# A change to a kernel

A Trainium2 kernel in raw Bass. Each change is traced through the code before it is run; then its result is given, and at the end why.

## The inputs

From the reference program:

~~~python
D_MODEL = 1024
BATCH = 1
SEQ = 256
DEPTH = 2
CHUNK = 64
N_MIXERS = 2
N_A_LAYERS = (DEPTH + 1) // 2
N_B_LAYERS = DEPTH // 2
EPS = 1e-6
RET_HEADS = 4
RET_QK_DIM = D_MODEL // RET_HEADS
RET_V_DIM = 2 * RET_QK_DIM
RET_V_WIDTH = RET_HEADS * RET_V_DIM
RET_IN_WIDTH = 2 * D_MODEL + 2 * RET_V_WIDTH
ROPE_BASE = 10000.0
SGU_BLOCK = 128
SGU_GROUPS = 8
SGU_FFN = 6 * D_MODEL
SGU_HALF = SGU_FFN // 2
SGU_GROUP_DIM = SGU_HALF // SGU_GROUPS
PEER_HEADS = 8
PEER_NKEYS = 128
PEER_EXPERTS = PEER_NKEYS * PEER_NKEYS
PEER_KEY_DIM = 256
PEER_HALF = PEER_KEY_DIM // 2
PEER_TOPK = 16
PEER_TOKEN_BLOCK = 128
DEPTH_2 = 1
MEM_LEN = 256
ATT_WIDTH = D_MODEL // 2
HEAD_DIM = 64
N_ATT_HEADS = ATT_WIDTH // HEAD_DIM
CONV_WIDTH = D_MODEL - ATT_WIDTH
CONV_K = 3
DILATED_PATTERNS = ((128, 1), (512, 4), (2048, 16))
N_MEM_HEADS = 4
MEM_HEAD_DIM = D_MODEL // N_MEM_HEADS
D_FF = 4 * D_MODEL
NORM_EPS = 1e-6
NEG_INF = -1e30
IN_COLS = 3 * ATT_WIDTH + 3 * CONV_WIDTH
def setup_inputs(seed=0):
    out = dict(first_inputs(seed))
    for name, value in second_inputs(seed + 1).items():
        if name != "x":
            out[name + "_2"] = value
    return out
def setup_inputs(seed=0):
    import zlib
    import numpy as np
    out = dict(_drawn_inputs(seed))
    spreads = {}
    factors = {'sgu_b_in': 4.619,
     'sgu_ln_g': 4.043,
     'sgu_ln_b': 7.774,
     'g_mix_2': 3.757,
     'g_attn_out_2': 8.0,
     'g_conv_out_2': 8.0,
     'g_xattn_2': 8.0,
     'g_mem_2': 8.0,
     'g_mlp_2': 4.993,
     'g_final_2': 2.736}
    for name, (base, spread) in spreads.items():
        noise = np.random.default_rng([zlib.crc32(name.encode()), seed]).standard_normal(out[name].shape)
        drawn = base * np.exp(spread * noise) if base else spread * noise
        out[name] = __import__('jax').numpy.asarray(drawn.astype(out[name].dtype))
    for name, factor in factors.items():
        out[name] = (out[name] * factor).astype(out[name].dtype)
    return out
~~~

## The kernel

This version passes the check below. Parts that the changes do not touch are left out, as marked.

~~~python
import collections
from contextlib import ExitStack
import numpy as np
import concourse.bass as bass
from concourse import mybir
F32 = mybir.dt.float32
F32R = mybir.dt.float32r
BF16 = mybir.dt.bfloat16
I32 = mybir.dt.int32
U32 = mybir.dt.uint32
ALU = mybir.AluOpType
ACT = mybir.ActivationFunctionType
AX_X = mybir.AxisListType.X
P = 128
D = 1024
S = 256
TT = S // P
# ... lines 18 to 26 left out
PEER_HEADS = 8
TOPK = 16
NKEYS = 128
EXPERTS = NKEYS * NKEYS
PICKS = PEER_HEADS * TOPK
UNITS = TT * PEER_HEADS
# ... lines 33 to 43 left out
DIAGS = 4
# ... lines 45 to 78 left out
    at, before, held = [], [], {}
# ... lines 80 to 91 left out
MODS = [(0, 1), (0, 0), (1, 0), (1, 1), (0, 2), (0, 3), (0, 4), (0, 5), (1, 2), (1, 3), (1, 4), (1, 5)]
# ... lines 93 to 97 left out
    place, before, held = [], [], {}
# ... lines 99 to 119 left out
def small_in_order():
# ... lines 121 to 125 left out
    for l in range(2):
        hT = turned(1 + 2 * l)
        out += hT[:2] + (mods(7) if l == 0 else []) + hT[2:]
        out += [("scores", l, c, t) for c in range(4) for t in range(TT)]
# ... lines 130 to 142 left out
def two_blocks(nc, w, out):
# ... lines 144 to 171 left out
    with ExitStack() as ctx:
        def sb(name, shape, dt=F32):
            return ctx.enter_context(nc.sbuf_tensor(name, shape, dt))
        def sem(name):
            return ctx.enter_context(nc.semaphore(name))
# ... lines 177 to 217 left out
        p_s, p_qT, p_keysT = at("p_s", 4096, TT, 2048), at("p_qT", 18432, 2, 4, S), at("p_keysT", 20480, 16, P)
# ... lines 219 to 223 left out
        p_row, p_top, p_pos = at("p_row", 22528, 2, NKEYS), at("p_top", 22784, 2, TOPK), at("p_pos", 22816, 2, TOPK, dt=U32)
        p_posf = at("p_posf", 22848, 2, TOPK)
        p_cand, p_best, p_at = at("p_cand", 22880, TOPK, TOPK), at("p_best", 23136, TOPK), at("p_at", 23152, TOPK, dt=U32)
        p_ij, p_ijf, p_eq = at("p_ij", 23168, 2, TOPK, dt=U32), at("p_ijf", 23200, 2, TOPK), at("p_eq", 23232, 2, 256)
        p_i, p_ef, p_d, p_e = (at("p_i", 23744, 2, TOPK), at("p_ef", 23776, TOPK), at("p_d", 23792, TOPK),
                               at("p_e", 23808, TOPK))
        p_idx, p_gate = at("p_idx", 23824, PICKS, dt=I32), at("p_gate", 23952, PICKS)
        p_z, p_dot, p_act, p_w = at("p_z", 24080, 8), at("p_dot", 24088, DOTS), at("p_act", 24104, DOTS), at("p_w", 24120, DOTS)
        p_iota, p_diag = col[:, 49:65], at("p_diag", 24160, DIAGS, P)
# ... lines 233 to 255 left out
        part, ss_last = ms, hp[1][:, 0:TT]
# ... lines 257 to 265 left out
        small_ready = sem("small_ready")
# ... lines 267 to 273 left out
        c_ready, ones_ready = sem("c_ready"), sem("ones_ready")
        x_ready, root_ready, h_ready = sem("x_ready"), sem("root_ready"), sem("h_ready")
        first_in = [sem(f"first_in{k}") for k in range(KD)]
        first_bias_in, first_used = sem("first_bias_in"), sem("first_used")
        ada_in = {a: sem(f"ada_in_{a[0]}{a[1]}") for a in ada_rows}
        ada_used, bias_zero = sem("ada_used"), sem("bias_zero")
        mod_gain_in, mod_gain_used = sem("mod_gain_in"), sem("mod_gain_used")
        kv_ready, kv_taken, mem_gain_in = sem("kv_ready"), sem("kv_taken"), sem("mem_gain_in")
        rope_ang, rope_raw, rope_ready = sem("rope_ang"), sem("rope_raw"), sem("rope_ready")
        scores_ready = sem("scores_ready")
        y_sq, y_ms, y_root, yg_ready = sem("y_sq"), sem("y_ms"), sem("y_root"), sem("yg_ready")
# ... lines 285 to 290 stand in the diff
        sgu_in, ws_in, ws_zero, ln_in = sem("sgu_in"), sem("ws_in"), sem("ws_zero"), sem("ln_in")
        v_raw, v_gelu, v_ms, v_root, v_ready, v_gained = (sem(n) for n in ("v_raw", "v_gelu", "v_ms", "v_root", "v_ready", "v_gained"))
        us_ready, us_done = sem("us_ready"), sem("us_done")
        mem_in, hyb_in = sem("mem_in"), sem("hyb_in")
        att_ready, att_sq = sem("att_ready"), sem("att_sq")
        sq_ready, cms_ready, croot_ready, mcv_ready = sem("sq_ready"), sem("cms_ready"), sem("croot_ready"), sem("mcv_ready")
        smax_ready, e_ready, p_ready = sem("smax_ready"), sem("e_ready"), sem("p_ready")
        arow_ready = sem("arow_ready")
        relu_ready, a_ready, a_low = sem("relu_ready"), sem("a_ready"), sem("a_low")
        out_ready, out_done = sem("out_ready"), sem("out_done")
        dve_step, act_step, pool_step = sem("dve_step"), sem("act_step"), sem("pool_step")
        conv_in_ready = sem("conv_in_ready")
        def own(eng, step):
            count, pending = [0], {}
            def did(ins, signal=step, value=None):
                if signal is step:
                    count[0] += 1
                    value = count[0]
                ins.then_inc(signal, 1)
                pending[signal.name] = (signal, value)
            def settle():
                for signal, value in pending.values():
                    eng.wait_ge(signal, value)
# ... lines 314 to 326 left out
        def taken_small(name):
            i = SMALL[name]
            return small_taken[i % 2], i // 2 + 1
        def sum_of(name):
            return pair[SUM[name] % 3]
        def small_of(name):
            return small[SMALL[name] % 2]
# ... lines 334 to 360 left out
        def load_ada(eng, j):
            (l, part), k, old = MODS[2 + j // KD], j % KD, ADA_BEFORE[j]
# ... lines 363 to 370 left out
            eng.dma_start(ada_rows[ADA_AT[j]], w["ada_w"][l, k * P:(k + 1) * P, part * D:(part + 1) * D]).then_inc(ada_landed[j][0], 16)
        def mod_of(v):
            l, part = MODS[v]
            return mod[:, part // 3, part % 3, :]
# ... lines 375 to 380 left out
        def wait_mod(eng, v):
            for half in range(2):
                eng.wait_ge(*taken_small(("mod", v, half)))
        block = ctx.enter_context(nc.Block())
        bc = lambda ap, shape: ap.broadcast_to(shape)
# ... lines 386 to 407 left out
        def _(pool):
            def load_gain(dst, row, signal):
                pool.dma_start(dst, bc(row.rearrange("(a d) -> a d", a=1), [P, D])).then_inc(signal, 16)
            def gathers(l):
                for s in range(TT * PICKS):
                    if s == 0:
                        pool.wait_ge(first_idx_ready, l + 1)
                    elif s == TOPK // 2 or s % TOPK == 0:
                        pool.wait_ge(idx_ready, l * UNITS + s // TOPK + 1)
                    if s == OPEN_AT:
                        pool.wait_ge(small_ready, SMALL[("scores", l, 3, TT - 1)] + 1)
                        if l == 0:
                            pool.dma_start(s_wsT, w["ws_turned"]).then_inc(ws_in, 16)
                    if l == 1 and s == 2 * OPEN_AT:
                        load_gain(mix_gain, w["g_mix_2"], mix_gain_in)
                        pool.dma_start(b_mask, w["att_mask"]).then_inc(hyb_in, 16)
                        pool.dma_start(b_ga, bc(w["g_attn_out_2"].rearrange("(a d) -> a d", a=1), [P, 512])).then_inc(hyb_in, 16)
                    if l == 1 and s == PICKS + TOPK:
# ... lines 426 to 435 left out
            def convolution():
# ... lines 437 to 442 left out
                for tap in (1, 2):
# ... lines 444 to 447 left out
                    did(G.tensor_tensor(b_cv, b_cv, b_sq, ALU.add))
# ... lines 449 to 454 left out
            gain_rows = {v: w["norm_mix" if part == 1 else "norm_ffn"][l:l + 1] for v, (l, part) in enumerate(MODS) if part in (1, 4)}
            def load_gain_and_bias(v):
                l, part = MODS[v]
                if v in gain_rows:
# ... lines 459 to 461 left out
                    pool.dma_start(mod_gain, bc(gain_rows[v], [P, D])).then_inc(mod_gain_in, 16)
# ... lines 463 to 466 left out
                pool.dma_start(bias_row[0:1, :], w["ada_b"][l:l + 1, part * D:(part + 1) * D]).then_inc(bias_in, 16)
# ... lines 468 to 472 left out
            pool.dma_start(mod_gain, bc(gain_rows[0], [P, D])).then_inc(mod_gain_in, 16)
# ... lines 474 to 476 left out
            pool.dma_start(s_vbias, bc(w["sgu_b_in"][0:1, HALF:2 * HALF], [P, HALF])).then_inc(sgu_in, 16)
            pool.dma_start(s_bs.rearrange("p g i -> p (g i)"), bc(w["sgu_b_s"].rearrange("a g i -> a (g i)"), [P, GROUPS * P])).then_inc(sgu_in, 16)
            modulation_rows(range(8, 9))
            pool.wait_ge(v_gelu, 3)
            pool.dma_start(s_lng, bc(w["sgu_ln_g"], [P, HALF])).then_inc(ln_in, 16)
            pool.dma_start(s_lnb, bc(w["sgu_ln_b"], [P, HALF])).then_inc(ln_in, 16)
# ... lines 483 to 485 left out
            pool.dma_start(m_row_gain, bc(w["g_mem_2"].rearrange("(a d) -> a d", a=1), [P, D])).then_inc(mem_gain_in, 16)
# ... lines 487 to 495 left out
        def _(pe):
# ... lines 497 to 500 left out
            def open_small(name):
                i = SMALL[name]
                if i >= 2:
                    pe.wait_ge(small_taken[i % 2], i // 2)
# ... lines 505 to 560 left out
            def sum_mod(v):
# ... lines 562 to 567 left out
                for half in range(2):
                    name = ("mod", v, half)
                    open_small(name)
                    nc.tensor.matmul(small_of(name)[:, :], ones[:], rows[:, half * 512:(half + 1) * 512],
                                     start=True, stop=True).then_inc(small_ready, 1)
            def keep_running(name, count):
                open_small(name)
                for _ in range(count):
                    nc.tensor.matmul(small_of(name)[:, :].rearrange("p (a b) -> p a b", b=P), ident[:],
                                     ones[:].unsqueeze(1).broadcast_to([P, 4, P]), start=True, stop=True)
            def turn_group(n, h, t, g):
                pe.wait_ge(h_ready, h_count(n, t, g))
                name = ("hT", n, t, g)
                open_small(name)
                for k in range(4):
                    mm = nc.tensor.transpose(small_of(name)[:, k * P:(k + 1) * P],
                                             h[:, t, (4 * g + k) * P:(4 * g + k + 1) * P], ident[:])
                mm.then_inc(small_ready, 1)
# ... lines 586 to 591 left out
            def first_tile(n, name, mat, c, step):
                if step == 0:
                    open_sum(name)
                    for g in range(2):
                        pe.wait_ge(*taken_small(("hT", n, 0, g)))
                tile_product(sum_of(name), mat, c, step, step, hT, 0, step == 0, step == 1)
            def second_tile(n, name, mat, c):
                for step in range(2):
                    pe.wait_ge(*taken_small(("hT", n, 1, step)))
# ... lines 601 to 606 left out
            def parts_of_hT(n):
                def wait(kb):
                    for t in range(TT):
                        pe.wait_ge(*taken_small(("hT", n, t, kb)))
                return wait
            def wait_hT(n):
                for t in range(TT):
                    for g in range(2):
                        pe.wait_ge(*taken_small(("hT", n, t, g)))
            def retention():
# ... lines 617 to 622 left out
                for h in range(RET_HEADS):
# ... lines 624 to 627 left out
                    open_small(name)
                    sc = small_of(name)
# ... lines 630 to 634 left out
                    mm.then_inc(small_ready, 1)
# ... lines 636 to 650 left out
                def turn_head(h):
                    pe.wait_ge(yg_ready, h + 1)
                    for b in (2 * h, 2 * h + 1):
                        name = ("ygT", b)
                        open_small(name)
                        for q in range(4):
                            t, f = q % 2, 2 * b + q // 2
                            mm = nc.tensor.transpose(small_of(name)[:, q * P:(q + 1) * P], r_g[:, t, f * P:(f + 1) * P], ident[:])
                        mm.then_inc(small_ready, 1)
                def next_head(kb):
                    if kb + 1 < RET_HEADS:
                        turn_head(kb + 1)
                    for b in (2 * kb, 2 * kb + 1):
                        pe.wait_ge(*taken_small(("ygT", b)))
# ... lines 665 to 667 left out
            def peer(l):
# ... lines 669 to 673 left out
                def head_product(l, head):
                    name, mat = ("query", l, 0), ("query", l)
                    if head == 0:
                        open_sum(name)
                    for kb in range(2):
                        for t in range(TT):
                            pe.wait_ge(*taken_small(("hT", n, t, kb)))
                        high, low = split(first_block_of[mat + (0,)] + kb)
                        for nt in (2 * head, 2 * head + 1):
                            for k in range(BK):
                                kk = kb * BK + k
                                n_tile = slice(nt * P, (nt + 1) * P)
                                for j, (a, b) in enumerate(((high, hT[0]), (high, hT[1]), (low, hT[0]))):
                                    mm = nc.tensor.matmul(sum_of(name)[:, head, nt % 2 * S:(nt % 2 + 1) * S], a[:, k, n_tile], b[:, kk, :],
                                                          start=(kk == 0 and nt % 2 == 0 and j == 0), stop=(kk == KD - 1 and j == 2),
                                                          skip_group_check=True)
                        if head and kb == 0:
                            mm.then_inc(w_used, 1)
                    mm.then_inc(sum_ready if head else head_ready, 1)
# ... lines 693 to 705 stand in the diff
                    for t in range(TT):
                        name = ("scores", l, c, t)
                        open_small(name)
                        for q in range(4):
                            mm = nc.tensor.matmul(small_of(name)[:, q * P:(q + 1) * P], p_qT[:, c % 2, q, t * P:(t + 1) * P],
                                                  p_keysT[:, 4 * c + q, :], start=True, stop=True)
                        mm.then_inc(small_ready, 1)
                head_product(l, 0)
                head_scores(l, 0)
                head_product(l, 1)
                head_scores(l, 1)
                columns_product(("query", l, 1), ("query", l), 1, hT)
                scores(1)
                def between(s):
                    if s in (2, 10, 18, 26):
                        part = (2, 10, 18, 26).index(s)
                        c = 2 + part // 2
                        columns_product(("query", l, c), ("query", l), c, hT, parts=(part % 2,))
                    if s in (16, 32):
                        scores(1 + s // 16)
# ... lines 726 to 741 left out
                    j = s // TOPK - KV_UNIT
                    if l == 1 and s % TOPK == TOPK // 2 and 0 <= j < 8:
                        memory_block(j // 2, j % 2)
                for i in range(UNITS):
                    t, h = divmod(i, PEER_HEADS)
# ... lines 747 to 750 left out
                    for k in range(h * TOPK, (h + 1) * TOPK):
# ... lines 752 to 788 left out
            def sgu():
# ... lines 790 to 800 left out
                def mix(b):
                    name = ("mixed", b)
                    open_small(name)
                    for q in range(2):
                        f = 2 * b + q
                        for t in range(TT):
                            mm = nc.tensor.matmul(small_of(name)[:, q * S + t * P:q * S + (t + 1) * P],
                                                  s_v[:, t, f * P:(f + 1) * P], s_wsT[:, f // (CU // GROUPS), :],
                                                  start=True, stop=True)
                    mm.then_inc(small_ready, 1)
# ... lines 811 to 819 left out
            def softmax_turned(tag, h, blocks_of):
                name = (tag + "T", h)
                open_small(name)
                for q, src in enumerate(blocks_of):
                    mm = nc.tensor.transpose(small_of(name)[:, q * P:(q + 1) * P], src, ident[:])
                mm.then_inc(small_ready, 1)
            def hybrid():
# ... lines 827 to 842 left out
                def att_out(b):
                    for j in range(2):
                        pe.wait_ge(*taken_small(("attT", 2 * b + j)))
                    name = ("atto", b)
                    open_small(name)
                    for j in range(2):
                        h, pT = 2 * b + j, b_pT[b % 2][:, j, :]
                        o = [small_of(name)[:, (2 * t + j) * HD:(2 * t + j + 1) * HD] for t in range(TT)]
# ... lines 851 to 854 left out
                    mm.then_inc(small_ready, 1)
# ... lines 856 to 879 left out
                for t in range(TT):
                    pe.wait_ge(arow_ready, t + 1)
                    name = ("att_rows", t)
                    open_small(name)
                    for q in range(4):
                        mm = nc.tensor.transpose(small_of(name)[:, q * P:(q + 1) * P], b_att[:, t, q * P:(q + 1) * P], ident[:])
                    mm.then_inc(small_ready, 1)
                for t in range(TT):
                    pe.wait_ge(*taken_small(("att_rows", t)))
                def out_tile(c, kb, t):
                    return tile_product(sum_of(("w_out", c)), ("w_out",), c, kb, kb, b_mT, t, kb == 0, kb == 1)
                for c in range(2):
# ... lines 892 to 895 left out
                    if c == 0:
                        pe.wait_ge(sq_ready, 1)
                        open_small(("conv_sq",))
                        for q in range(4):
                            mm = nc.tensor.matmul(small_of(("conv_sq",))[:, 0:S], ones[:], b_sq[:, q, :], start=(q == 0), stop=(q == 3))
                        mm.then_inc(small_ready, 1)
# ... lines 902 to 909 left out
            def memory():
                def scores(h):
# ... lines 912 to 922 left out
                def attend(h):
                    pe.wait_ge(*taken_small(("mattT", h)))
                    name = ("matto", h)
                    open_small(name)
                    for e in range(2):
                        for m in range(2):
                            mm = nc.tensor.matmul(small_of(name)[:, e * S:(e + 1) * S],
                                                  m_v[:, m, h * S + e * P:h * S + (e + 1) * P], n_pT[:, h % 2, m, :],
                                                  start=(m == 0), stop=(m == 1))
                    mm.then_inc(small_ready, 1)
                def later_heads(kb):
# ... lines 934 to 939 left out
                    for h in (2, 3):
                        pe.wait_ge(*taken_small(("matto", h)))
                columns_product(("q_mem", 0), ("q_mem",), 0, hT, before=parts_of_hT(7), during=turn_late(7, b_h))
                pe.wait_ge(*taken_sum(("q_mem", 0)))
                scores(0)
                scores(1)
# ... lines 946 to 949 left out
                scores(2)
# ... lines 951 to 953 left out
                for h in range(2):
                    pe.wait_ge(*taken_small(("matto", h)))
# ... lines 956 to 979 left out
        def _(dve):
            did, settle = own(dve, dve_step)
            chose, chose_before = own(dve, choice_step)
# ... lines 983 to 992 left out
            def low_of(dst, high, full, name=None, signal=(dve_step, None)):
                lowered[0] += 1
                dve.wait_ge(t_high, lowered[0])
                did(V.tensor_tensor(dst, full, high.bitcast(F32), ALU.subtract), *(taken_small(name) if name else signal))
            def lows_hT(n, groups=ALL):
                for t, g in groups:
                    name = ("hT", n, t, g)
                    place = (slice(None), slice(4 * g, 4 * g + 4), slice(t * P, (t + 1) * P))
                    low_of(hT_low[place], hT_high[place], small_of(name)[:, :].rearrange("p (k t) -> p k t", t=P), name)
            ada_done = [0]
            def adas(count):
                for j in range(ada_done[0], ada_done[0] + count):
# ... lines 1005 to 1011 left out
                    if k == KD - 1 and v > 2:
                        dve.wait_ge(small_ready, SMALL[("mod", v - 1, 1)] + 1)
                    did(V.scalar_tensor_tensor(out=summed(v) if k == KD - 1 else rows, in0=rows, scalar=col[:, k:k + 1], in1=ada_rows[ADA_AT[j - 1]] if k else bias_row,
                                               op0=ALU.mult, op1=ALU.add), ada_used, j + 1)
# ... lines 1016 to 1021 left out
            def scale_row(v):
                scaled[0] += 1
                dve.wait_ge(mod_gain_in, 16 * scaled[0])
                for half in range(2):
                    name, part = ("mod", v, half), slice(half * 512, (half + 1) * 512)
                    dve.wait_ge(small_ready, SMALL[name] + 1)
                    did(V.scalar_tensor_tensor(out=mod_of(v)[:, part], in0=small_of(name)[:, :], scalar=1.0, in1=mod_gain[:, part],
                                               op0=ALU.add, op1=ALU.mult), *taken_small(name))
                settle()
                dve.sem_inc(mod_gain_used, 1)
            def norm(n, src, dst, scale, shift=None, shift_mod=None, begun=False):
# ... lines 1033 to 1047 left out
                for t, g in ALL:
# ... lines 1049 to 1051 left out
                    else:
                        ins = V.scalar_tensor_tensor(out=dst[:, t, half(g)], in0=dst[:, t, half(g)], scalar=rstd[:, t:t + 1], in1=shift[:, half(g)],
                                                     op0=ALU.mult, op1=ALU.add)
                    did(ins, h_ready, h_count(n, t, g))
            def finish_tile(n, t, h, shift):
# ... lines 1057 to 1061 left out
                for g in range(2):
                    did(V.scalar_tensor_tensor(out=h[:, t, half(g)], in0=h[:, t, half(g)], scalar=rstd[:, t:t + 1], in1=shift[:, half(g)],
                                               op0=ALU.mult, op1=ALU.add), h_ready, h_count(n, t, g))
            def first_half_scaled(h, scale):
                dve.sem_inc(x_half, 1)
                did(V.tensor_tensor(h[:, :, 0:512], x[:, :, 0:512], bc(scale[:, 0:512].unsqueeze(1), [P, TT, 512]), ALU.mult))
# ... lines 1068 to 1072 left out
            def last_product_and_norm(n, name, tmp, gate, h, scale, shift, shift_mod):
                wait_mod(dve, shift_mod)
                for t in range(TT):
# ... lines 1076 to 1080 left out
                    did(V.tensor_tensor(xc, xc, tmp[:, t, :], ALU.add))
# ... lines 1082 to 1087 left out
            def product_by_halves(n, name, g, scale):
                dve.wait_ge(sum_ready, SUM[name] + 1)
                for t in range(TT):
                    xc = x[:, t, half(g)]
                    did(V.tensor_tensor(xc, xc, sum_of(name)[:, t, :], ALU.add), *(taken_sum(name) if t else (dve_step, None)))
# ... lines 1093 to 1099 left out
            def add_product(name, c, tmp, gate=None):
# ... lines 1101 to 1103 left out
                if gate is None:
                    did(V.tensor_tensor(xc, xc, acc[:, :, :], ALU.add), *taken_sum(name))
                else:
                    did(V.tensor_tensor(tmp, acc[:, :, :], bc(gate[:, c * 512:(c + 1) * 512].unsqueeze(1), [P, TT, 512]), ALU.mult),
                        *taken_sum(name))
                    settle()
                    did(V.tensor_tensor(xc, xc, tmp, ALU.add))
                settle()
            def first_modulations():
                dve.wait_ge(c_ready, 1)
                dve.wait_ge(first_bias_in, 16)
                for k in range(KD):
# ... lines 1116 to 1119 left out
                    if k < KD - 1:
                        did(V.scalar_tensor_tensor(out=rows, in0=rows, scalar=col[:, k:k + 1], in1=before, op0=ALU.mult, op1=ALU.add),
                            first_used, k + 1)
                for v in range(2):
                    rows = first_rows[KD - 1][:, 1 - v, :]
                    did(V.scalar_tensor_tensor(out=rows, in0=rows, scalar=col[:, KD - 1:KD], in1=first_rows[KD - 2][:, 1 - v, :],
                                               op0=ALU.mult, op1=ALU.add), first_used, KD + v)
# ... lines 1127 to 1130 left out
                for t in range(TT):
# ... lines 1132 to 1137 left out
                    for g in range(2):
                        did(V.scalar_tensor_tensor(out=r_h[:, t, half(g)], in0=r_h[:, t, half(g)], scalar=rstd[:, t:t + 1], in1=mod[:, 0, 0, half(g)],
                                                   op0=ALU.mult, op1=ALU.add), h_ready, h_count(0, t, g))
# ... lines 1141 to 1144 left out
            def rotary_tables():
# ... lines 1146 to 1155 left out
                for part in (TWO_PI_1, TWO_PI_2, TWO_PI_3):
                    did(V.scalar_tensor_tensor(out=r_ang, in0=r_turn, scalar=-part, in1=r_ang, op0=ALU.mult, op1=ALU.add))
# ... lines 1158 to 1162 left out
                did(V.tensor_scalar(r_cos, r_turn, -2.0, 1.0, ALU.mult, ALU.add))
                settle()
            def rotate(c):
# ... lines 1166 to 1171 left out
                cs, sn = bc(r_cos.unsqueeze(1), both), bc(r_sin.unsqueeze(1), both)
# ... lines 1173 to 1181 left out
                did(V.tensor_tensor(d[:, :, 1, :], d[:, :, 1, :], tb, ALU.add), rope_ready, c + 1)
                settle()
            def retention():
# ... lines 1185 to 1193 left out
                for h in range(RET_HEADS):
                    name = ("ret_s", h)
                    dve.wait_ge(small_ready, SMALL[name] + 1)
                    did(V.tensor_tensor(r_sT[:, h, :], small_of(name)[:, 0:384], r_decay[:, h, :], ALU.mult),
                        *taken_small(name))
# ... lines 1199 to 1201 left out
                def yg_low(h):
                    for b in (2 * h, 2 * h + 1):
                        name = ("ygT", b)
                        low_of(r_ygT[1][:, 2 * b:2 * b + 2, :].rearrange("p f t -> p (f t)"),
                               r_ygT[0][:, 2 * b:2 * b + 2, :].rearrange("p f t -> p (f t)"), small_of(name)[:, :], name)
                for h in range(RET_HEADS):
                    dve.wait_ge(y_sq, 2 * (h + 1))
                    did(V.tensor_scalar(hs[:, 2:4], hs[:, 0:2], 1.0 / 512, EPS, ALU.mult, ALU.add), y_ms, h + 1)
# ... lines 1210 to 1232 left out
                lows(first_block_of[("ret_out", 1)] + 3)
                scale_row(MOD[0, 4])
                first_half_scaled(p_h, mod[:, 1, 1, :])
                last_product_and_norm(1, ("ret_out", 1), r_tmp, mod[:, 0, 2, :], p_h, mod[:, 1, 1, :], mod[:, 1, 0, :], MOD[0, 3])
            def choose(l, i, step):
                t, h = divmod(i, PEER_HEADS)
                unit = l * UNITS + i
                sq = [P, TOPK, TOPK]
                cand = p_cand.rearrange("p a b -> p (a b)")
                rows = [p_s[:, t, h * 256 + p * P:h * 256 + (p + 1) * P] for p in range(2)]
# ... lines 1243 to 1249 stand in the diff
                    for p in range(2):
                        chose(V.max_index(p_pos[:, p, 0:8], p_top[:, p, 0:8], rows[p]))
                elif step == 2:
                    for p in range(2):
                        chose(V.match_replace(p_row[:, p, :], p_top[:, p, 0:8], rows[p], LOWEST))
                elif step == 3:
                    for p in range(2):
                        chose(V.max(p_top[:, p, 8:16], p_row[:, p, :]))
                elif step == 4:
                    for p in range(2):
                        chose(V.max_index(p_pos[:, p, 8:16], p_top[:, p, 8:16], p_row[:, p, :]))
                elif step == 5:
                    chose(V.tensor_copy(p_posf, p_pos))
                    chose(V.tensor_tensor(p_cand, bc(p_top[:, 0, :].unsqueeze(2), sq), bc(p_top[:, 1, :].unsqueeze(1), sq), ALU.add))
                elif step == 6:
                    chose(V.max(p_best[:, 0:8], cand))
                elif step == 7:
                    chose(V.max_index(p_at[:, 0:8], p_best[:, 0:8], cand))
                elif step == 8:
                    chose(V.match_replace(cand, p_best[:, 0:8], cand, LOWEST))
                elif step == 9:
                    chose(V.max(p_best[:, 8:16], cand))
                elif step == 10:
                    chose(V.tensor_scalar(p_d, p_best, p_best[:, 0:1], None, ALU.subtract), best_ready, unit + 1)
                    chose(V.max_index(p_at[:, 8:16], p_best[:, 8:16], cand))
                elif step == 11:
                    chose(V.tensor_scalar(p_ij[:, 0, :], p_at, 4, None, ALU.logical_shift_right))
                    chose(V.tensor_scalar(p_ij[:, 1, :], p_at, 15, None, ALU.bitwise_and))
                elif step == 12:
                    chose(V.tensor_copy(p_ijf, p_ij))
                elif step == 13:
                    for p in range(2):
                        chose(V.tensor_tensor(eqs[p], bc(p_ijf[:, p, :].unsqueeze(2), sq), bc(p_iota.unsqueeze(1), sq), ALU.is_equal))
                    dve.wait_ge(exp_ready, unit + 1)
                    chose(V.tensor_reduce(p_z[:, 0:1], p_e, AX_X, ALU.add))
                elif step == 14:
                    for p in range(2):
                        chose(V.tensor_tensor(eqs[p], eqs[p], bc(p_posf[:, p, :].unsqueeze(1), sq), ALU.mult))
                    chose(V.reciprocal(p_z[:, 1:2], p_z[:, 0:1]))
                elif step == 15:
                    chose(V.tensor_reduce(p_i.rearrange("p a b -> p (a b)"), p_eq.rearrange("p a (b c) -> p (a b) c", c=TOPK), AX_X, ALU.add))
                    chose(V.tensor_scalar(p_gate[:, h * TOPK:(h + 1) * TOPK], p_e, p_z[:, 1:2], None, ALU.mult))
                    chose_before()
                    chose(V.tensor_scalar(p_ef, p_i[:, 0, :], float(NKEYS), float(l * EXPERTS), ALU.mult, ALU.add))
                    chose_before()
# ... lines 1295 to 1329 stand in the diff
                chose(V.reciprocal(p_z[:, 1:2], p_z[:, 0:1]))
                chose_before()
                chose(V.tensor_scalar(p_gate[:, 0:TOPK], p_e, p_z[:, 1:2], None, ALU.mult), gate_ready, l + 1)
            def dot(l, s):
                dve.wait_ge(*landed[l, s])
                n = l * TT * PICKS + s
                u = uv_rows[SLOT[l][s]][:, 0, :]
                V.tensor_tensor_reduce(out=u, in0=u, in1=p_h[:, s // PICKS, :], scale=1.0, scalar=0.0, op0=ALU.mult, op1=ALU.add,
                                       accum_out=p_dot[:, n % DOTS:n % DOTS + 1]).then_inc(dot_ready, 1)
            def peer(l):
                n = 1 + 2 * l
# ... lines 1341 to 1348 left out
                for i in range(UNITS):
# ... lines 1350 to 1352 left out
                    for k in range(TOPK):
                        dot(l, i * TOPK + k)
                        late = LEAD + 2
                        if i == 0 and k < STEPS // 2:
                            choose(l, 1, 2 * k)
                            choose(l, 1, 2 * k + 1)
                        if 0 < i < UNITS - 1 and k < late:
                            choose(l, i + 1, k + LEAD)
                        if i + 2 < UNITS and k >= late:
                            choose(l, i + 2, k - late)
                        s = i * TOPK + k
# ... lines 1364 to 1418 left out
            def add_experts(l, t):
# ... lines 1420 to 1424 left out
                did(V.tensor_tensor(x[:, t, :], x[:, t, :], p_tmp, ALU.add))
                settle()
            def us_low(b):
                high = s_us[0][:, 2 * b:2 * b + 2, :].rearrange("p f (t i) -> p t f i", i=P)
                us = s_t[:, 4 + 2 * (b % 2):6 + 2 * (b % 2), :].rearrange("p f (t i) -> p t f i", i=P)
                low_of(s_us[1][:, :, 2 * b:2 * b + 2, :], high, us, signal=(us_done, b + 1))
            def sgu():
# ... lines 1432 to 1436 left out
                for c in range(6):
# ... lines 1438 to 1443 left out
                    did(V.tensor_tensor(vc, sum_of(name)[:, :, :], bc(s_vbias[:, c * BN:(c + 1) * BN].unsqueeze(1), [P, TT, BN]), ALU.add),
# ... lines 1445 to 1449 left out
                for c in range(6):
                    lows_and_adas(first_block_of[("sgu_u", c)] + 2, (1, 1) if c < 5 else (1,))
                    if c == 0:
# ... lines 1453 to 1457 left out
                        did(V.tensor_scalar(ms[:], s_mean[:, :, 1], 1.0, EPS, ALU.mult, ALU.add), v_ms, 1)
# ... lines 1459 to 1463 left out
                    if c < 4:
                        t = c % 2
                        centre = c < 2
                        did(V.scalar_tensor_tensor(out=s_v[:, t, :], in0=s_v[:, t, :], scalar=s_mean[:, t, 0:1] if centre else rstd[:, t:t + 1],
                                                   in1=s_lng if centre else s_lnb, op0=ALU.subtract if centre else ALU.mult,
                                                   op1=ALU.mult if centre else ALU.add), *((v_gained, t + 1) if centre else (v_ready, t + 1)))
                for b in range(CU // 2):
                    name = ("mixed", b)
                    dve.wait_ge(small_ready, SMALL[name] + 1)
                    for q in range(2):
                        g = (2 * b + q) // (CU // GROUPS)
                        did(V.tensor_tensor(s_t[:, 2 * (b % 2) + q, :].rearrange("p (t i) -> p t i", i=P),
                                            small_of(name)[:, q * S:(q + 1) * S].rearrange("p (t i) -> p t i", i=P),
                                            bc(s_bs[:, g, :].unsqueeze(1), [P, TT, P]), ALU.add),
                            *((dve_step, None) if q == 0 else taken_small(name)))
# ... lines 1479 to 1499 left out
            def hybrid():
                def att_max(b):
                    name, stat = ("att", b), b_stat[:, b % 2]
                    dve.wait_ge(sum_ready, SUM[name] + 1)
                    for t in range(TT):
                        part, keys = slice(t * P, t * P + (t + 1) * P), (t + 1) * P
                        did(V.tensor_tensor(b_e[:, b % 2, :, part], sum_of(name)[:, :, t * S:t * S + keys],
                                            bc(b_mask[:, part].unsqueeze(1), [P, 2, keys]), ALU.add), *(taken_sum(name) if t else (dve_step, None)))
                    settle()
                    for t in range(TT):
                        did(V.tensor_reduce(stat[:, 0, 2 * t:2 * t + 2], b_e[:, b % 2, :, t * P:t * P + (t + 1) * P], AX_X, ALU.max))
# ... lines 1511 to 1517 left out
                def att_take(b):
                    name, split_heads = ("atto", b), dict(t=TT, j=2)
                    dve.wait_ge(small_ready, SMALL[name] + 1)
                    did(V.tensor_tensor(b_att[:, :, b * P:(b + 1) * P].rearrange("p t (j e) -> p t j e", j=2),
                                        small_of(name)[:, 0:2 * P].rearrange("p (t j e) -> p t j e", **split_heads),
                                        bc(b_stat[:, b % 2, 3, :].rearrange("p (t j) -> p t j", **split_heads).unsqueeze(3), [P, TT, 2, HD]), ALU.mult),
                        *taken_small(name))
# ... lines 1525 to 1557 left out
                did(V.tensor_scalar(ms[:], hs[:, 0:2], 1.0 / 512, EPS, ALU.mult, ALU.add))
# ... lines 1559 to 1566 left out
                for t in range(TT):
                    name = ("att_rows", t)
                    low_of(b_mT[1][:, 0:4, t * P:(t + 1) * P], b_mT[0][:, 0:4, t * P:(t + 1) * P],
                           small_of(name)[:, :].rearrange("p (k t) -> p k t", t=P), name)
                lows(out_first + 2)
                name = ("conv_sq",)
                dve.wait_ge(small_ready, SMALL[name] + 1)
                did(V.tensor_scalar(b_rs, small_of(name)[:, 0:S], 1.0 / 512, EPS, ALU.mult, ALU.add), *taken_small(name))
# ... lines 1575 to 1592 left out
            def memory():
# ... lines 1594 to 1601 left out
                def head_max(h):
                    name, hm = ("matt", h), hp[h % 2]
                    dve.wait_ge(sum_ready, SUM[name] + 1)
                    did(V.tensor_reduce(hm[:, 0:2], sum_of(name)[:, :, 0:S], AX_X, ALU.max))
# ... lines 1606 to 1617 left out
                for h in range(0, MEM_HEADS, 2):
# ... lines 1619 to 1626 left out
                    for g in (h, h + 1):
                        name = ("matto", g)
                        low_of(n_oT[1][:, 2 * g:2 * g + 2, :].rearrange("p e t -> p (e t)"),
                               n_oT[0][:, 2 * g:2 * g + 2, :].rearrange("p e t -> p (e t)"), small_of(name)[:, :], name)
# ... lines 1631 to 1638 left out
            def mlp():
                for c in range(8):
                    lows(block_after(("up",), c))
                    if c == 0:
                        dve.wait_ge(root_ready, norm_count(8, 1))
                        did(V.tensor_scalar(ms[:], ss[:], 1.0 / D, EPS, ALU.mult, ALU.add))
# ... lines 1645 to 1652 left out
                def add_scaled(c, t):
                    name, xc = ("down", c), x[:, t, half(c)]
                    did(V.scalar_tensor_tensor(out=xc, in0=sum_of(name)[:, t, :], scalar=rstd[:, t:t + 1], in1=xc, op0=ALU.mult, op1=ALU.add),
# ... lines 1656 to 1690 left out
        def _(act):
# ... lines 1692 to 1719 left out
            def first_half_root(n):
# ... lines 1721 to 1724 left out
                did(A.activation(part[:], ss[:], ACT.Identity, scale=1.0 / D, bias=eps[:, 0:1]))
                settle()
            def last_half_root(n, t):
# ... lines 1728 to 1730 left out
                did(A.activation(root[:, one], ss_last[:, one], ACT.Sqrt, scale=1.0 / D, bias=part[:, one]), root_ready, norm_count(n, t))
# ... lines 1732 to 1746 left out
            def take_hT(n, groups=ALL):
                for t, g in groups:
                    name = ("hT", n, t, g)
                    act.wait_ge(small_ready, SMALL[name] + 1)
                    high_of(hT_high[:, 4 * g:4 * g + 4, t * P:(t + 1) * P],
                            small_of(name)[:, :].rearrange("p (k t) -> p k t", t=P))
            def take_small(name, dst, src):
                act.wait_ge(small_ready, SMALL[name] + 1)
                did(A.activation(dst, src, ACT.Copy), *taken_small(name))
# ... lines 1756 to 1760 left out
            def take_mod(v):
                for half in range(2):
                    name = ("mod", v, half)
                    take_small(name, mod_of(v)[:, half * 512:(half + 1) * 512], small_of(name)[:, :])
            def retention():
# ... lines 1766 to 1783 left out
                def yg_high(h):
                    for b in (2 * h, 2 * h + 1):
                        act.wait_ge(small_ready, SMALL[("ygT", b)] + 1)
                        high_of(r_ygT[0][:, 2 * b:2 * b + 2, :].rearrange("p f t -> p (f t)"), small_of(("ygT", b))[:, :])
# ... lines 1788 to 1809 left out
                last_half_root(1, 0)
                take_hT(1, ((0, 0), (0, 1)))
                last_half_root(1, 1)
                take_mod(7)
            def load_keys(l):
                act.dma_start(p_keysT, w["keys_turned"][l]).then_inc(keys_in, 16)
            def peer(l):
                n = 1 + 2 * l
                take_hT(n, ((1, 0), (1, 1)))
                def exponentials(i):
                    act.wait_ge(best_ready, l * UNITS + i + 1)
# ... lines 1821 to 1829 stand in the diff
                        take_small(name, p_s[:, t, c * 512:(c + 1) * 512], small_of(name)[:, :])
                first = query_first[l]
# ... lines 1832 to 1842 stand in the diff
                highs(first + 4)
                take_query(1)
                take_scores(1)
                for i in range(UNITS):
                    if l == 1 and i in (5, 7, 9, 11):
                        c = (i - KV_UNIT) // 2 - 1
                        act.wait_ge(kv_ready, c + 1)
                        dst = columns(m_kT[:, 4 * c:4 * c + 4, :]) if c < 2 else m_v[:, :, (c - 2) * 512:(c - 1) * 512]
                        did(A.activation(dst, pair[kv_pair][:, :, :], ACT.Copy), kv_taken, c + 1)
                    for k in range(TOPK):
                        s = i * TOPK + k
# ... lines 1854 to 1865 left out
                        if k == (6 if i == 0 else 4) and i + 1 < UNITS:
# ... lines 1867 to 1871 left out
                        if s in (18, 34):
                            take_scores(2 + s // 34)
# ... lines 1874 to 1934 left out
            def hybrid():
# ... lines 1936 to 1943 left out
                def take_turned(b):
                    for j in range(2):
                        name = ("attT", 2 * b + j)
                        take_small(name, b_pT[b % 2][:, j, :], small_of(name)[:, 0:384])
# ... lines 1948 to 1974 left out
                for t in range(TT):
                    act.wait_ge(small_ready, SMALL[("att_rows", t)] + 1)
                    high_of(b_mT[0][:, 0:4, t * P:(t + 1) * P], small_of(("att_rows", t))[:, :].rearrange("p (k t) -> p k t", t=P))
# ... lines 1978 to 1984 left out
            def memory():
# ... lines 1986 to 1988 left out
                def exponentials(h):
                    act.wait_ge(smax_ready, ATT_PAIRS + h + 1)
                    if h >= 2:
                        act.wait_ge(*taken_small(("mattT", h - 2)))
# ... lines 1993 to 1995 left out
                def turned_and_out(h):
                    for g in (h, h + 1):
                        take_small(("mattT", g), n_pT[:, g % 2, :, :].rearrange("p m t -> p (m t)"), small_of(("mattT", g))[:, :])
                    for g in (h, h + 1):
                        act.wait_ge(small_ready, SMALL[("matto", g)] + 1)
                        high_of(n_oT[0][:, 2 * g:2 * g + 2, :].rearrange("p e t -> p (e t)"), small_of(("matto", g))[:, :])
# ... lines 2002 to 2037 left out
            act.dma_start(r_pos, bc(w["positions"], [P, S])).then_inc(rope_in, 16)
# ... lines 2039 to 2054 left out
def shape_constants():
# ... lines 2056 to 2071 left out
    return {"ident": np.eye(P, dtype=f), "decay": decay, "att_mask": fold(mask),
            "inv_freq": inv_freq, "iota": np.tile(np.arange(TOPK, dtype=f), (P, 1))}
# ... lines 2074 to 2105 left out
~~~

## The check

Each version is built for the chip and then run in the instruction-level simulator with its race detector on. The run must end, and the outputs must be finite and agree with the reference within bounds. A version can fail by a data race, a semaphore race, a deadlock, NaN or inf, wrong values, a read of memory that it has not written, or a refusal by the build. The simulator fills memory that was never written with NaN and refuses most reads of bytes that still belong to an earlier tile.

## Change 1, to the kernel above

~~~diff
--- before.py
+++ after.py
@@ -285,6 +285,7 @@
         keys_in = sem("keys_in")
         best_ready, exp_ready, idx_ready = sem("best_ready"), sem("exp_ready"), sem("idx_ready")
         first_idx_ready, gate_ready = sem("first_idx_ready"), sem("gate_ready")
+        first_scores, first_found = sem("first_scores"), sem("first_found")
         uv_in = [sem(f"uv_in{i}") for i in range(ROW_SLOTS)]
         dot_ready, diag_ready, uv_used = sem("dot_ready"), sem("diag_ready"), sem("uv_used")
         choice_step = sem("choice_step")
@@ -693,13 +694,20 @@
                 def head_scores(l, head):
                     pe.wait_ge(keys_in, 16 * (l + 1))
                     pe.wait_ge(head_taken, l + 1) if head == 0 else pe.wait_ge(*taken_sum(("query", l, 0)))
-                    name = ("scores", l, 0, head)
-                    open_small(name)
-                    for q in range(4):
-                        t, part = divmod(q, 2)
-                        mm = nc.tensor.matmul(small_of(name)[:, q * P:(q + 1) * P], p_qT[:, 0, 2 * head + part, t * P:(t + 1) * P],
-                                              p_keysT[:, 2 * head + part, :], start=True, stop=True)
-                    mm.then_inc(small_ready, 1)
+                    if head:
+                        pe.wait_ge(first_found, l + 1)
+                    for t in range(TT):
+                        name = ("scores", l, 0, t)
+                        if head == 0:
+                            open_small(name)
+                        for part in range(2):
+                            q = 2 * head + part
+                            mm = nc.tensor.matmul(small_of(name)[:, q * P:(q + 1) * P], p_qT[:, 0, q, t * P:(t + 1) * P],
+                                                  p_keysT[:, q, :], start=True, stop=True)
+                        if head:
+                            mm.then_inc(small_ready, 1)
+                        elif t == 0:
+                            mm.then_inc(first_scores, 1)
                 def scores(c):
                     pe.wait_ge(keys_in, 16 * (l + 1))
                     pe.wait_ge(*taken_sum(("query", l, c)))
@@ -1243,7 +1251,7 @@
                 eqs = [p_eq[:, p, :].rearrange("p (a b) -> p a b", b=TOPK) for p in range(2)]
                 chose_before()
                 if step == 0:
-                    dve.wait_ge(*taken_small(("scores", l, h // 2, t if h > 1 else h)))
+                    dve.wait_ge(*taken_small(("scores", l, h // 2, t)))
                     for p in range(2):
                         chose(V.max(p_top[:, p, 0:8], rows[p]))
                 elif step == 1:
@@ -1295,35 +1303,50 @@
                     chose(V.tensor_tensor(p_idx[:, h * TOPK:(h + 1) * TOPK], p_ef, p_i[:, 1, :], ALU.add), idx_ready, unit + 1)
             def choose_first(l):
                 h8 = TOPK // 2
-                cand = p_cand.rearrange("p a b -> p (a b)")
+                name = ("scores", l, 0, 0)
+                raw = [small_of(name)[:, p * P:(p + 1) * P] for p in range(2)]
+                cand8 = p_cand.rearrange("p a b -> p (a b)")[:, 0:h8 * h8]
                 eq4 = p_eq.rearrange("p a (b c) -> p a b c", c=TOPK)
-                def rows_of(part, *signal):
-                    sq = [P, h8, TOPK]
+                def rows_of(part, width, *signal):
+                    sq = [P, h8, width]
                     picks = slice(part * h8, (part + 1) * h8)
-                    chose(V.tensor_scalar(p_ij[:, 0, picks], p_at[:, picks], 4, None, ALU.logical_shift_right))
-                    chose(V.tensor_scalar(p_ij[:, 1, picks], p_at[:, picks], 15, None, ALU.bitwise_and))
+                    chose(V.tensor_scalar(p_ij[:, 0, picks], p_at[:, picks], width.bit_length() - 1, None, ALU.logical_shift_right))
+                    chose(V.tensor_scalar(p_ij[:, 1, picks], p_at[:, picks], width - 1, None, ALU.bitwise_and))
                     chose_before()
                     chose(V.tensor_copy(p_ijf[:, :, picks], p_ij[:, :, picks]))
                     chose_before()
                     for p in range(2):
-                        chose(V.tensor_tensor(eq4[:, p, picks, :], bc(p_ijf[:, p, picks].unsqueeze(2), sq), bc(p_iota.unsqueeze(1), sq), ALU.is_equal))
+                        chose(V.tensor_tensor(eq4[:, p, picks, 0:width], bc(p_ijf[:, p, picks].unsqueeze(2), sq), bc(p_iota[:, 0:width].unsqueeze(1), sq), ALU.is_equal))
                     chose_before()
                     for p in range(2):
-                        chose(V.tensor_tensor(eq4[:, p, picks, :], eq4[:, p, picks, :], bc(p_posf[:, p, :].unsqueeze(1), sq), ALU.mult))
+                        chose(V.tensor_tensor(eq4[:, p, picks, 0:width], eq4[:, p, picks, 0:width], bc(p_posf[:, p, 0:width].unsqueeze(1), sq), ALU.mult))
                     chose_before()
-                    chose(V.tensor_reduce(p_i[:, :, picks], eq4[:, :, picks, :], AX_X, ALU.add))
+                    chose(V.tensor_reduce(p_i[:, :, picks], eq4[:, :, picks, 0:width], AX_X, ALU.add))
                     chose_before()
                     chose(V.tensor_scalar(p_ef[:, picks], p_i[:, 0, picks], float(NKEYS), float(l * EXPERTS), ALU.mult, ALU.add))
                     chose_before()
                     chose(V.tensor_tensor(p_idx[:, picks], p_ef[:, picks], p_i[:, 1, picks], ALU.add), *signal)
-                for step in range(8):
+                dve.wait_ge(first_scores, l + 1)
+                for p in range(2):
+                    chose(V.max(p_top[:, p, 0:8], raw[p]))
+                chose_before()
+                for p in range(2):
+                    chose(V.max_index(p_pos[:, p, 0:8], p_top[:, p, 0:8], raw[p]), *((first_found, l + 1) if p else ()))
+                chose_before()
+                chose(V.tensor_copy(p_posf[:, :, 0:h8], p_pos[:, :, 0:h8]))
+                chose(V.tensor_tensor(cand8.rearrange("p (a b) -> p a b", b=h8), bc(p_top[:, 0, 0:h8].unsqueeze(2), [P, h8, h8]),
+                                      bc(p_top[:, 1, 0:h8].unsqueeze(1), [P, h8, h8]), ALU.add))
+                chose_before()
+                chose(V.max(p_best[:, 0:8], cand8))
+                chose_before()
+                chose(V.max_index(p_at[:, 0:8], p_best[:, 0:8], cand8))
+                chose_before()
+                rows_of(0, h8, first_idx_ready, l + 1)
+                dve.wait_ge(*taken_small(name))
+                for step in (2, 3, 4, 5, 6, 8, 9, 10):
                     choose(l, 0, step)
                 chose_before()
-                rows_of(0, first_idx_ready, l + 1)
-                for step in range(8, 11):
-                    choose(l, 0, step)
-                chose_before()
-                rows_of(1, idx_ready, l * UNITS + 1)
+                rows_of(1, TOPK, idx_ready, l * UNITS + 1)
                 dve.wait_ge(exp_ready, l * UNITS + 1)
                 chose(V.tensor_reduce(p_z[:, 0:1], p_e, AX_X, ALU.add))
                 chose_before()
@@ -1821,9 +1844,6 @@
                     did(A.activation(p_e, p_d, ACT.Exp), exp_ready, l * UNITS + i + 1)
                 def take_query(c):
                     take_sum(("query", l, c), columns(p_qT[:, c % 2]))
-                def take_head_scores(head):
-                    name = ("scores", l, 0, head)
-                    take_small(name, p_s[:, :, head * S:(head + 1) * S], small_of(name)[:, :].rearrange("p (t k) -> p t k", t=TT))
                 def take_scores(c):
                     for t in range(TT):
                         name = ("scores", l, c, t)
@@ -1832,11 +1852,10 @@
                 highs(first + 3)
                 act.wait_ge(head_ready, l + 1)
                 did(A.activation(p_qT[:, 0, 0:2, :].rearrange("p a t -> p (a t)"), sum_of(("query", l, 0))[:, 0, :], ACT.Copy), head_taken, l + 1)
-                take_head_scores(0)
                 act.wait_ge(sum_ready, SUM[("query", l, 0)] + 1)
                 did(A.activation(p_qT[:, 0, 2:4, :].rearrange("p a t -> p (a t)"), sum_of(("query", l, 0))[:, 1, :], ACT.Copy),
                     *taken_sum(("query", l, 0)))
-                take_head_scores(1)
+                take_scores(0)
                 exponentials(0)
                 if l == 1:
                     norm_root(6, m_h)
~~~

### Trace

**1. Inventory, in diff order.**
- Semaphores: `first_scores` and `first_found` are added.
- PE `head_scores`: both tiles `("scores", l, 0, t)` are opened at head 0. Each call writes columns q = 2·head+part of both tiles. `first_scores` rises at head 0, t = 0; `small_ready` rises twice at head 1.
- DVE `choose`, step 0: the awaited name changes to `("scores", l, h // 2, t)`.
- DVE `choose_first`: it reads the PSUM tile as `raw`, works on an 8×8 `cand8`, and gives `rows_of` a `width`. It then runs steps 2, 3, 4, 5, 6, 8, 9, 10.
- ACT: `take_head_scores` is removed, and `take_scores(0)` follows the second copy into `p_qT`.

**2. Do the two open tiles share a buffer or break the ring?** `small_in_order` appends `("scores", l, c, t) for c in range(4) for t in range(TT)`, so the two names are neighbours i and i+1. `small[SMALL[name] % 2]` therefore gives two different buffers. Before them come the hT tiles and, for l = 0, `mods(7)`. `open_small` waits `small_taken[i % 2] >= i // 2` for each. Nothing printed opens a tile between the two heads: `head_product(l, 1)` writes `sum_of` only. At head 1 no opening is needed, since PE still owns both buffers.

**3. Counts of `small_ready`.** Before, each head raised it once, for names i and i+1. Now head 1 raises it at t = 0 and at t = 1, also for i and i+1 in that order. ACT's `take_scores(0)` waits `SMALL[name] + 1` for each. The count stays in step for `scores(1)` and later.

**4. Column layout.** Tile t holds q at `q*P`. ACT copies 512 columns to `p_s[:, t, 0:512]`. `choose` reads `h * 256 + p * P`: for h = 1, p = 0 that is column 256, which is q = 2. The head-1 operand `p_qT[:, 0, q, ...]` with q = 2, 3 comes from the second copy, and PE waits `taken_sum(("query", l, 0))` for it. Head 0 uses q = 0, 1, covered by `head_taken`. The layout is right.

**5. Can PE write bank A while DVE reads `raw`?** After raising `first_scores`, PE writes tile t = 1, the other buffer, and then `sum_of`. Its next write to A follows `pe.wait_ge(first_found, l + 1)`. That increment sits on the p = 1 `max_index`, the last of four raw reads; the two `max` reads were settled by `chose_before()`, and the p = 0 `max_index` precedes it on DVE's queue, which the Trainium skill's PSUM page calls strict FIFO. ACT reads A only after head 1's `small_ready`, hence after `first_found`. No two engines meet in the bank.

**6. Does head 1's `start=True` spoil columns 0–255?** The Trainium skill's PSUM page states that `first_mm` clears the bits of the bank and leaves the data. No group accumulates across these matmuls: each has `start=True, stop=True`. Columns 0–255 keep their head-0 values for ACT's copy.

**7. Is there a wait cycle?** PE at `head_scores(l, 1)` needs DVE's `first_found`. DVE needs `first_scores`, raised before `head_product(l, 1)`. Next, DVE waits `taken_small(name)`, which needs ACT, which needs `small_ready` from head 1, which needs `first_found` (already raised) and `taken_sum`. ACT raises `taken_sum` before `take_scores(0)`, waiting only on `sum_ready`. No cycle appears.

Could DVE stall ahead of `choose_first` on something now later? Lines 1341–1348 are left out. ACT's `highs(first + 4)` already stood behind `exponentials(0)`, which needs `best_ready` from `choose_first`; DVE could not have needed it earlier. `highs(first + 3)` precedes `head_ready` on ACT. The `w_used` increment of head 1, kb = 0 and its `sum_ready` come before PE's new wait. The only ACT work that newly depends on DVE is the copy of the scores.

**8. Removed wait at the start of `choose_first`.** DVE now writes `p_top`, `p_pos` and the rest after `first_scores`, not after ACT's copy. Does that lose an ordering with earlier users of those bytes? PE raised `first_scores` after waiting `head_taken`, so it carries ACT's progress to that point. The old copy added only itself. `p_s` is first read at step 2, after `dve.wait_ge(*taken_small(name))`, so the moved read is covered.

**9. The 8×8 arithmetic.** The eight greatest sums lie within the top eight of each list. `cand8` is 64 values, all written. `max_index` gives 0..63; width 8 gives shift 8.bit_length() − 1 = 3 and mask 7. Width 16 gives shift 4 and mask 15, as before. `eq4[:, p, picks, 0:8]` is [P, 8, 8] and matches `sq`; `p_posf[:, p, 0:8]` is copied first; the reduce takes [P, 2, 8, 8] to [P, 2, 8].

**10. The second half.** Step 2 reads `p_s` and writes it with the top eight replaced to `p_row`; steps 3 and 4 find ranks 8–15 in `p_row`. `p_top[0:8]` came from PSUM and is matched in ACT's fp32 copy. Could the copy alter bits? Both are fp32 and the function is Copy, an identity, so values match. Step 5 rewrites all of `p_posf` and `p_cand`; each `choose` opens with `chose_before()`, which orders it behind the reads of `cand8`. Step 6 finds the same eight maxima, and step 8 strikes them out. Step 7 would rewrite `p_at[0:8]`, which nobody reads now: `rows_of(1, TOPK, ...)` uses picks 8..15, filled by step 10.

**11. Signals and operand legality.** `first_idx_ready` goes up once per layer with l+1 and `idx_ready` once for unit 0; `first_found` and `first_scores` reach 1 and then 2. Pending entries for `choice_step` and `first_found` are both waited on by `chose_before`. `max` and `max_index` take one PSUM tensor each, fp32, within VectorE's limit; the other operand is SBUF.

**12. Step 0 name.** Unit 1 (t = 0, h = 1) waits `(l, 0, 0)`, whose copy now includes columns 256–511. Unit 8 (t = 1, h = 0) waits `(l, 0, 1)`. Both names hold the rows read.

**13. Weighing.** The riskiest new access is DVE's direct read of a PSUM tile that PE later writes again; `pe.wait_ge(first_found, l + 1)` closes it. The remaining doubt is the omitted DVE lines before `choose_first`. The forecast is that the version should pass.

Verdict before the run: it passes the check (chance of passing: 83 in 100).

### Result

The version passed the check. It also gave the right result on a Trainium2 chip.

## Why change 1 passed

A near version failed with a data race:

~~~text
PsumBankConflict: PSUM bank conflict (core 0): PE WRITE(small0) and the earlier DVE READ(small0) both use PSUM bank 6, partitions 0-31, and nothing orders them: the earlier instruction is DVE instruction #199 and engine PE is only synchronized with DVE instructions through #193.
Prior Instruction I-11231 : DVE MaxIndex out=[dt.uint32@p_pos_99_set+16:[[32, 128], [1, 8]]] in=[dt.float32@p_top_98_set+16:[[32, 128], [1, 8]], dt.float32@small0_set+128:[[512, 128], [1, 128]]]  update:S[choice_step]++1
[cut]
~~~

From that version to this one:

~~~diff
--- before.py
+++ after.py
@@ -286,5 +286,5 @@
         best_ready, exp_ready, idx_ready = sem("best_ready"), sem("exp_ready"), sem("idx_ready")
         first_idx_ready, gate_ready = sem("first_idx_ready"), sem("gate_ready")
-        first_scores = sem("first_scores")
+        first_scores, first_found = sem("first_scores"), sem("first_found")
         uv_in = [sem(f"uv_in{i}") for i in range(ROW_SLOTS)]
         dot_ready, diag_ready, uv_used = sem("dot_ready"), sem("diag_ready"), sem("uv_used")
@@ -695,4 +695,6 @@
                     pe.wait_ge(keys_in, 16 * (l + 1))
                     pe.wait_ge(head_taken, l + 1) if head == 0 else pe.wait_ge(*taken_sum(("query", l, 0)))
+                    if head:
+                        pe.wait_ge(first_found, l + 1)
                     for t in range(TT):
                         name = ("scores", l, 0, t)
@@ -1330,5 +1332,5 @@
                 chose_before()
                 for p in range(2):
-                    chose(V.max_index(p_pos[:, p, 0:8], p_top[:, p, 0:8], raw[p]))
+                    chose(V.max_index(p_pos[:, p, 0:8], p_top[:, p, 0:8], raw[p]), *((first_found, l + 1) if p else ()))
                 chose_before()
                 chose(V.tensor_copy(p_posf[:, :, 0:h8], p_pos[:, :, 0:h8]))
@@ -1854,5 +1856,4 @@
                 did(A.activation(p_qT[:, 0, 2:4, :].rearrange("p a t -> p (a t)"), sum_of(("query", l, 0))[:, 1, :], ACT.Copy),
                     *taken_sum(("query", l, 0)))
-                act.wait_ge(first_idx_ready, l + 1)
                 take_scores(0)
                 exponentials(0)
~~~

The risky place is the DVE reading the scores tile straight from PSUM (`raw`) while PE still owns that tile and writes its other half at head 1. The line that holds it is `pe.wait_ge(first_found, l + 1)`. Its increment sits on the p = 1 `max_index`, the last of the four raw reads.

In the near version that `max_index` raised only `choice_step`, which the printed PE lines do not await. The message names the pair: a PE write of `small0` against a DVE MaxIndex reading `small0` at +128, the p = 1 half. PE was synchronized only through #193, while the read is #199. Head 1 writes other columns, but the Trainium skill's PSUM page says any two engines collide on the same bank and quadrant, even at disjoint columns. That rule decides the case, and the message reports bank 6, partitions 0-31.

The near version did order ACT, through `act.wait_ge(first_idx_ready, l + 1)`, but left PE free. Now ACT's copy waits for head 1's `small_ready`, which follows `first_found`, so dropping ACT's wait is safe.

The rest holds: `start=True` clears bits and not data, so columns 0–255 survive head 1, and no wait cycle forms because `first_scores` rises before PE's new wait.

The trace in hindsight. The forecast was right. Step 5 decided it: it placed `first_found` on the last raw read and PE's wait before its next write to that bank, the very pair the near version's message names. Recounted: the `small_ready` total, shift 3 and mask 7 for width 8, column 256 for q = 2, and unit 8 as t = 1, h = 0 all agree. Steps 7 and 8 rested partly on left-out lines ahead of `choose_first`; the pass settles that doubt for the simulator, and the chip run gave the right result.

To carry over. When an engine starts reading a PSUM tile before its producer has finished the rest of that bank, check that the producer's next write waits for the last such read, even where the columns are disjoint.
